# A change to a kernel

A Trainium2 kernel in raw Bass. Each change is traced through the code before it is run; then its result is given, and at the end why.

## The inputs

From the reference program:

~~~python
D_MODEL = 1024
BATCH = 1
SEQ = 512
DEPTH = 1
HEAD_DIM = 64
A_GROUPS = ((128, 1), (512, 4), (2048, 16))
A_HEADS = 4
B_Q_HEADS = 8
B_KV_HEADS = 2
B_GROUP = B_Q_HEADS // B_KV_HEADS
B_WINDOW = 128
C_HEADS = 4
X_HEADS = 4
MEM_LEN = 256
D_FF = -(-8 * D_MODEL // (3 * 256)) * 256
NUM_BUCKETS = 32
MAX_DISTANCE = 2048
BLOCK = 128
N_A_BIAS = len(A_GROUPS) * A_HEADS
N_BIAS_HEADS = N_A_BIAS + B_Q_HEADS
FGATE_BIAS = 3.0
NEG_INF = -1e30
LN_EPS = 1e-5
ALPHA = (2 * DEPTH) ** 0.25
BETA = (8 * DEPTH) ** -0.25
IN_SPLITS = (
    len(A_GROUPS) * A_HEADS * HEAD_DIM,
    len(A_GROUPS) * A_HEADS * HEAD_DIM,
    len(A_GROUPS) * A_HEADS * HEAD_DIM,
    B_Q_HEADS * HEAD_DIM,
    B_KV_HEADS * HEAD_DIM,
    B_KV_HEADS * HEAD_DIM,
    C_HEADS * HEAD_DIM,
    C_HEADS * HEAD_DIM,
    C_HEADS * HEAD_DIM,
    C_HEADS,
    3 * D_MODEL,
)
IN_WIDTH = sum(IN_SPLITS)
SPLIT_POINTS = [int(p) for p in np.cumsum(IN_SPLITS)[:-1]]
~~~

The reference program's inputs, by name, type and shape:

~~~text
x: float32 [1, 512, 1024]
mem: float32 [1, 256, 1024]
w_in: float32 [1, 1024, 6916]
b_in: float32 [1, 6916]
attn_sinks: float32 [1, 8]
w_branch_a: float32 [1, 256, 1024]
w_branch_b: float32 [1, 512, 1024]
w_branch_c: float32 [1, 256, 1024]
w_mix_out: float32 [1, 1024, 1024]
ln1_g: float32 [1, 1024]
ln1_b: float32 [1, 1024]
w_xq: float32 [1, 1024, 256]
w_xkv: float32 [1, 1024, 512]
w_xo: float32 [1, 256, 1024]
ln2_g: float32 [1, 1024]
ln2_b: float32 [1, 1024]
w_ffn_in: float32 [1, 1024, 5632]
w_ffn_out: float32 [1, 2816, 1024]
ln3_g: float32 [1, 1024]
ln3_b: float32 [1, 1024]
rel_bias: float32 [32, 20]
~~~

## The kernel

This version passes the check below. Parts that the changes do not touch are left out, as marked.

~~~python
from contextlib import ExitStack
import numpy as np
import concourse.bass as bass
from concourse import mybir
from concourse.alu_op_type import AluOpType as ALU
F32 = mybir.dt.float32
F32R = mybir.dt.float32r
BF16 = mybir.dt.bfloat16
ACT = mybir.ActivationFunctionType
P = 128
D = 1024
SEQ = 512
MEM = 256
DH = 64
KT = D // P
TT = SEQ // P
N_AH, N_G = 4, 3
N_BH, N_BKV, N_CH, N_XH = 8, 2, 4, 4
D_FF = 2816
# ... lines 20 to 23 left out
SCALE = DH ** -0.5
# ... lines 25 to 31 left out
VBC_N = 128 + 256 + 4
SEG1, SEG4, SEG16 = 3 * P - 1, 2 * P - 1, 2 * P - 1
SEG_N = SEG1 + SEG4 + SEG16
PT_SLOTS = 4
# ... lines 36 to 38 left out
LINE_PAD = 112
# ... lines 40 to 59 left out
T_QA, T_KA, T_KC, T_QB, T_N = 0, 6, 12, 16, 22
T_KB, T_QC, T_MASK, T_RECIP, T_WIDE = T_KA, T_KA + 2, T_KC + 2, T_QA + 2, T_QA + 4
# ... lines 62 to 65 left out
PQA = 6
# ... lines 67 to 75 stand in the diff
PO = PF + 2 * (D_FF // P)
P_END = PO + D_FF // P
N_PAIR = D // 256
# ... lines 79 to 84 left out
N_TAIL = 6
def band_at(t):
    return 0 if t == 0 else P + (t - 1) * 256
N_SELF = 12
N_GROUP_PAIRS = 22
C_AT = [0, 128, 384, 768]
C_SCORES_AT = [10, 12, 14, 16]
# ... lines 92 to 105 left out
        base, pair, part = 2048 * h, h - h % 2, h % 2
        even, odd = head_units(pair), head_units(pair + 1)
        banks = [even[2 * part], odd[2 * part], even[2 * part + 1], odd[2 * part + 1]]
        g0 = band_groups(base)
        groups = [(g0[0][0], g0[0][1], "A0", h, True, False), (g0[1][0], g0[1][1], "A0", h, False, True)]
        for at, kind, b0, first in ((1, "A1", 896, True), (3, "A2", 1408, False)):
# ... lines 112 to 114 left out
    for pair in range(N_BH // 2):
# ... lines 116 to 125 left out
        pair, at = h - h % 2, [2048 * h + a for a in C_AT]
# ... lines 127 to 149 left out
    order, split = [], PVBC
# ... lines 151 to 160 left out
        first = 2 * j - 7 if j < 8 else C_SCORES_AT[j - 8]
# ... lines 162 to 164 left out
def build_layer(nc, A, out):
    JOBS = make_jobs() + make_cross_jobs()
    SIDE = side_work(JOBS)
    N_JOB = len(JOBS)
    units_before, groups_before = [0], [0]
    for banks, groups, _ in JOBS:
# ... lines 171 to 179 left out
    group_list = []
    for j, (_, groups, _) in enumerate(JOBS):
# ... lines 182 to 188 left out
    acc_end, acc_of, acc_kind, acc_open = [], {}, [], {}
    for n, (j, g) in enumerate(group_list):
        kind, h, first, last = JOBS[j][1][g][2:]
# ... lines 192 to 199 left out
    N_ACC = len(acc_end)
    N_XACC = 2 * N_XH
    FIRST_X = N_ACC - N_XACC
# ... lines 203 to 211 stand in the diff
    w_xkv = A["w_xkv"][0].rearrange("(k p) n -> p k n", p=P)
# ... lines 213 to 219 left out
    with ExitStack() as ctx:
        def sem(name):
            return ctx.enter_context(nc.semaphore(name))
        def sb(name, shape, dt=F32, stack=None):
            return (stack or ctx).enter_context(nc.sbuf_tensor(name, shape, dt))
        sb("pad_base", [P, 96])
        raw = [sb(f"raw{i}", [P, 2048]) for i in range(2)]
        w_hi = [sb(f"w_hi{i}", [P, 1024], F32R) for i in range(2)]
        w_lo = [sb(f"w_lo{i}", [P, 1024], F32R) for i in range(2)]
        xt_hi = sb("xt_hi", [P, KT, SEQ], F32R)
        xt_lo = sb("xt_lo", [P, KT, SEQ], F32R)
        ident = sb("ident", [P, P])
# ... lines 232 to 244 left out
        psum_ = sb("psum_", [P, 64])
        rsum = sb("rsum", [P, 64])
# ... lines 247 to 261 left out
        sb("pad_line", [P, PAD_LINE])
# ... lines 263 to 268 stand in the diff
        with ExitStack() as st:
            qk = sb("qk", [P, T_N, SEQ], F32, st)
# ... lines 271 to 276 left out
            prob = sb("prob", [P, 4, 2048], F32, st)
# ... lines 278 to 295 left out
        PAD_V = TT * (768 + VBC_N) - KT * SEQ + LINE_PAD
        with ExitStack() as keep:
# ... lines 298 to 303 left out
            with ExitStack() as st:
                k_hi = sb("k_hi", [P, 2, 1024], F32R, st)
                k_lo = sb("k_lo", [P, 2, 1024], F32R, st)
                sb("pad_k", [P, 512], F32, st)
                with ExitStack() as st2:
# ... lines 309 to 311 left out
                    m_hi = sb("m_hi", [P, KT, SEQ], F32R, st2)
                    m_lo = sb("m_lo", [P, KT, SEQ], F32R, st2)
                with ExitStack() as st2:
# ... lines 315 to 331 stand in the diff
        ps = ctx.enter_context(nc.psum_tensor("ps", [P, 8, 512], F32))
        raw_in = [sem(f"raw_in{i}") for i in range(2)]
        first_in = sem("first_in")
        hi_done, lo_done, piece_done = sem("hi_done"), sem("lo_done"), sem("piece_done")
        x_in = [sem(f"x_in{t}") for t in range(TT)]
        mem_in, small_in, resid_in = sem("mem_in"), sem("small_in"), sem("resid_in")
        const_ready = sem("const_ready")
        turned, turn_hi, turn_lo = sem("turned"), sem("turn_hi"), sem("turn_lo")
        mem_turned, mem_hi, mem_lo = sem("mem_turned"), sem("mem_hi"), sem("mem_lo")
# ... lines 341 to 343 left out
        neg_ready, exp_done, rsum_ready = sem("neg_ready"), sem("exp_done"), sem("rsum_ready")
        prob_dve, prob_pool = sem("prob_dve"), sem("prob_pool")
        esink_done = sem("esink_done")
        pt_ps, pt_act, pt_dve, av_done = sem("pt_ps"), sem("pt_act"), sem("pt_dve"), sem("av_done")
        acc_act, acc_dve = sem("acc_act"), sem("acc_dve")
        recip_wide, recip_ps, recip_out = sem("recip_wide"), sem("recip_ps"), sem("recip_out")
        dve_step = sem("dve_step")
        pool_step = sem("pool_step")
        parts_ready, moved_ps, diff_ready, comb_exp = sem("parts_ready"), sem("moved_ps"), sem("diff_ready"), sem("comb_exp")
        fparts_ready, back_ps, factor_ready = sem("fparts_ready"), sem("back_ps"), sem("factor_ready")
        abs_ready, act_f, lparts_ready, cum_ps, cum_ready, cumt_ps, cumt_out = (
            sem("abs_ready"), sem("act_f"), sem("lparts_ready"), sem("cum_ps"), sem("cum_ready"), sem("cumt_ps"), sem("cumt_out"))
        o_hi_done, o_lo_done = sem("o_hi_done"), sem("o_lo_done")
        o_ab_hi, o_ab_lo = sem("o_ab_hi"), sem("o_ab_lo")
        sig_done, merged_even, merged_odd = sem("sig_done"), sem("merged_even"), sem("merged_odd")
        merge_step, ffn_step = sem("merge_step"), sem("ffn_step")
# ... lines 360 to 366 stand in the diff
            if kind == "X":
                return 48 + 8 * (t // 2) + 2 * h + t % 2
# ... lines 369 to 398 stand in the diff
        def pt_count(n):
            first_x = groups_before[N_SELF]
            if n >= first_x:
# ... lines 402 to 433 stand in the diff
                return p - 5
            return p - 1
        def raw_piece(p):
            hi, lo = split_slot(p)
# ... lines 438 to 441 left out
            if PVBC <= p < PQB:
                n = 2 * VBC_N
                return r[:, i * n:(i + 1) * n], hi[:, 0:n], lo[:, 0:n]
            if is_tile_piece(p):
                v = r[:, :].rearrange("p (k c) -> p k c", k=KT)[:, :, i * P:(i + 1) * P]
# ... lines 447 to 453 stand in the diff
            c = chunk_of(p)
            first = 2 * c if p <= PQB + 4 else 2 * c - 1
            return p - first, c % 2
        def last_piece(c):
            return 2 * c + 1 if c < 13 else 2 * c
        def chunk_loads(c):
            r = raw[c % 2]
            k8 = r[:, :].rearrange("p (k c) -> p k c", k=KT)
# ... lines 462 to 470 left out
            if p < PQB:
                k0 = 4 * (c - 9)
# ... lines 473 to 475 left out
            if c < 13:
                n0 = QB + 256 * (c - 11)
                return [(k8, w_in[:, :, n0:n0 + 256])]
            if c == 13:
                return [(r[:, 0:1024].rearrange("p (k c) -> p k c", k=KT), w_in[:, :, KB:KB + 128])]
# ... lines 481 to 493 stand in the diff
        CG, CM, CF, CO = 16, 32, 40, 40 + 2 * FF_PAIR
# ... lines 495 to 584 left out
        def _(pool):
# ... lines 586 to 615 left out
            def scale_probs(j):
                for v, f in scale_units(j):
                    pool.tensor_scalar(v, v, f, None, ALU.mult).then_inc(prob_pool, 1)
# ... lines 619 to 636 left out
            for m in range(N_OUT_AB):
# ... lines 638 to 641 left out
                pool.tensor_copy(o_hi[:, m, :], qk[:, OUT_TILES[m], :]).then_inc(o_ab_hi, 1)
# ... lines 643 to 650 stand in the diff
                pool.wait_ge(pool_step, steps)
                pool.tensor_tensor(rstd[:, t:t + 1], var[:, t:t + 1], half[:, 0:1], ALU.pow).then_inc(rstd_done, 1)
        @block.scalar
        def _(act):
            def split(p):
                c = chunk_of(p)
                if p == 0:
                    act.wait_ge(first_in, 16)
                else:
                    act.wait_ge(raw_in[c % 2], arrive_at[c])
                if p >= 2:
                    act.wait_ge(piece_done, slot_spent(p))
                src, hi, _ = raw_piece(p)
                act.copy(hi, src).then_inc(hi_done, 1)
# ... lines 665 to 685 left out
            def pt_drain(n):
                if pt_count(n)[0] is pt_act:
                    j, g = group_list[n]
                    act.wait_ge(pt_ps, n + 1)
                    if n >= PT_SLOTS:
# ... lines 691 to 697 stand in the diff
                act.copy(qk[half_, k // 2, :], ps[half_, acc_bank(2 * k), :]).then_inc(acc_act, 1)
            def recip_copy(k):
# ... lines 700 to 711 stand in the diff
                turn_drain(n, n)
                if n == 1:
                    split(0)
# ... lines 715 to 752 left out
            act.wait_ge(acc_dve, N_OUT)
# ... lines 754 to 757 left out
            def gate_iteration(i, last, first=False):
                for q in range(8):
# ... lines 760 to 766 stand in the diff
                        br, b = q // 2, q % 2
                        act.wait_ge(piece_done, i * 8 + (p + 1))
                        act.activation(sg[:, q, :], ps[:, q, :], ACT.Sigmoid,
                                       bias=bias_t[:, bass.ds(i * 2 + (30 + 8 * br + b), 1)]).then_inc(sig_done, 1)
            def gate_split(i, q, wrap):
# ... lines 772 to 777 left out
                act.wait_ge(piece_done, (i + wrap) * 8 + (p - 1))
                v = raw[slot][:, :].rearrange("p (k c) -> p k c", k=KT)[:, :, (q % 2) * P:(q % 2 + 1) * P]
                act.copy(w_hi[p % 2][:, :].rearrange("p (k c) -> p k c", k=KT), v).then_inc(hi_done, 1)
            gate_iteration(0, False, first=True)
# ... lines 782 to 792 stand in the diff
                if n:
                    act.wait_ge(sq_done, n)
                act.activation(squares[:, :], resid[:, t, :], ACT.Square, bias=neg_mean[:, t:t + 1],
                               accum_out=sq_sum[:, t:t + 1]).then_inc(sq_done, 1)
# ... lines 797 to 835 stand in the diff
            F_BASE = [arrive_at[CF - 2], arrive_at[CF - 1]]
            def ffn_split(i, q, wrap):
                p = PF + q
                slot = (q // 2) % 2
                act.wait_ge(raw_in[slot], (i + wrap) * 16 + (F_BASE[slot] + 16))
                act.wait_ge(piece_done, (i + wrap) * 4 + (p - 1))
# ... lines 842 to 863 left out
        def _(dve):
# ... lines 865 to 869 left out
            def f32(ap):
                return ap.bitcast(F32)
            def rest_of(p):
                dve.wait_ge(hi_done, p + 1)
                src, hi, lo = raw_piece(p)
                dve.tensor_tensor(lo, src, f32(hi), ALU.subtract).then_inc(lo_done, 1)
# ... lines 876 to 974 left out
            def scale_probs(j, part=slice(0, None)):
                for v, f in list(scale_units(j))[part]:
                    dve.tensor_scalar(v, v, f, None, ALU.mult).then_inc(prob_dve, 1)
            def pt_drain(n):
                if pt_count(n)[0] is pt_dve:
                    j, g = group_list[n]
                    dve.wait_ge(pt_ps, n + 1)
                    if n >= PT_SLOTS:
# ... lines 983 to 996 stand in the diff
                bank = acc_bank(2 * k)
                dve.wait_ge(av_done, acc_end[2 * k + 1] + 1)
                if kind == "A0":
                    dve.wait_ge(acc_act, k + 1)
                    half_ = slice(64 * (h % 2), 64 * (h % 2) + 64)
                    o = qk[half_, h // 2, :].rearrange("p (i s) -> p i s", s=4)
                    dve.tensor_tensor(o, ps[acc_half("A1", h), bank, :].rearrange("p (s i) -> p i s", s=4), o,
                                      ALU.add).then_inc(acc_dve, 1)
# ... lines 1005 to 1131 left out
            def gate_iteration(i, last):
                for q in range(8):
                    if 0 < q < 7:
                        gate_rest(i, q + 1, 0)
                    if q >= 6:
# ... lines 1137 to 1145 left out
                            dve.wait_ge(merge_step, step(0))
# ... lines 1147 to 1153 stand in the diff
                            merged_even if b == 0 else merged_odd, 1)
# ... lines 1155 to 1157 left out
                        dve.wait_ge(merged_even if b == 0 else merged_odd, i + 1)
# ... lines 1159 to 1163 left out
            gate_iteration(0, False)
# ... lines 1165 to 1175 stand in the diff
                        dve.wait_ge(rows_done, (2 * TT - 1) * (n // TT) + 2 * t + c + 1)
# ... lines 1177 to 1182 stand in the diff
            def norm_last(n):
# ... lines 1184 to 1192 left out
            def norm_out(n):
                t = n % TT
                v = resid[:, t, :]
                if t == 0:
                    dve.wait_ge(gb_in, 32 * (n // TT + 1))
                dve.wait_ge(sq_done, n + 1)
                link(dve.scalar_tensor_tensor(out=v, in0=v, scalar=neg_mean[:, t:t + 1], in1=gb[:, 0, :], op0=ALU.add, op1=ALU.mult))
                dve.wait_ge(rstd_done, n + 1)
                dve.scalar_tensor_tensor(out=v, in0=v, scalar=rstd[:, t:t + 1], in1=gb[:, 1, :], op0=ALU.mult,
                                         op1=ALU.add).then_inc(norm_done, 1)
# ... lines 1203 to 1282 stand in the diff
                p = PF + q
# ... lines 1284 to 1286 left out
                dve.tensor_tensor(w_lo[s][:, :].rearrange("p (k c) -> p k c", k=KT), v,
                                  f32(w_hi[s][:, :]).rearrange("p (k c) -> p k c", k=KT), ALU.subtract).then_inc(lo_done, 1)
# ... lines 1289 to 1323 left out
        def _(pe):
# ... lines 1325 to 1328 left out
            def tile_piece(p, bank, a_hi=xt_hi, a_lo=xt_lo, cols=slice(0, SEQ), at=0, signal=True):
                wh, wl = (w.rearrange("p (k c) -> p k c", k=KT) for w in split_slot(p))
                n = cols.stop - cols.start
                for k in range(KT):
                    ins = mm3(ps[:, bank, at:at + n], wh[:, k, :], wl[:, k, :], a_hi[:, k, cols], a_lo[:, k, cols],
                              k == 0, k == KT - 1)
                if signal:
                    ins.then_inc(piece_done, 1)
                return ins
# ... lines 1338 to 1445 left out
            def v_tile(kind, h, kb):
# ... lines 1447 to 1453 left out
                if kind == "C":
                    return vbc[:, kb, 128 + h * DH:128 + (h + 1) * DH]
                return vx[:, kb, h * DH:(h + 1) * DH]
# ... lines 1457 to 1471 stand in the diff
                pe.wait_ge(acc_dve, k)
                for t in range(TT):
# ... lines 1474 to 1479 stand in the diff
                    j, g = group_list[i]
# ... lines 1481 to 1489 stand in the diff
                    src = ptx if j >= N_SELF else pt
                    work.append([(ps[acc_half(kind, h), acc_bank(m), q0:q0 + cols], v_tile(kind, h, kb),
# ... lines 1492 to 1494 left out
                for x in range(max(len(a), len(b))):
                    for one in (a, b):
                        y = x - max(len(a), len(b)) + len(one)
                        if y >= 0:
                            dst, lhs, rhs, start, stop = one[y]
# ... lines 1500 to 1573 left out
            def gate_iteration(i, first=False):
# ... lines 1575 to 1587 left out
                for b in range(2):
# ... lines 1589 to 1599 left out
                    ins.then_inc(piece_done, 1)
# ... lines 1601 to 1603 left out
            def rows_part(p, k, t, n, a_hi, a_lo, start, stop):
                w_h, w_l = split_slot(p)
# ... lines 1606 to 1613 stand in the diff
                        if ready:
                            ready(k)
                        for n in range(2):
                            ins = rows_part(p0 + k, k, t, n, a_hi, a_lo, k == 0, k == n_k - 1)
# ... lines 1618 to 1624 stand in the diff
                            ins.then_inc(piece_done, 1)
                    if t < TT - 1 or n == 0:
                        ins.then_inc(rows_done, 1)
            def turn_tile(k, t):
                pe.wait_ge(norm_done, TT * (k - 1) + t + 1)
# ... lines 1630 to 1698 stand in the diff
                    pe.wait_ge(lo_done, PF + q + 1)
                    ins = tile_piece(PF + q, q, cols=slice(256 * half_t, 256 * half_t + 256), at=256 * half_t, signal=False)
                    if half_t == 1:
                        ins.then_inc(piece_done, 1)
# ... lines 1703 to 1729 left out
def v_piece_two(pe, p, w_hi, w_lo, x_hi, x_lo, ps, k0, tiles, place, mm3, pick):
    wh, wl = (w[p % 2][:, :].rearrange("p (k c) -> p k c", k=4) for w in (w_hi, w_lo))
    for kk in range(4):
        k = k0 + kk
        for t in tiles:
            bank, c0 = place(t)
            a_hi, a_lo = pick(x_hi, k, t), pick(x_lo, k, t)
            dst = ps[:, bank, c0:c0 + 256]
            first = k == 0 and c0 == 0
            pe.matmul(dst, a_hi, wh[:, kk, :], start=first, stop=False, skip_group_check=True)
            pe.matmul(dst, a_lo, wh[:, kk, :], start=False, stop=False, skip_group_check=True)
            ins = pe.matmul(dst, a_hi, wl[:, kk, :], start=False, stop=(k == KT - 1), skip_group_check=True)
    return ins
# ... lines 1743 to 1756 left out
~~~

## The check

Each version is built for the chip and then run in the instruction-level simulator with its race detector on. The run must end, and the outputs must be finite and agree with the reference within bounds. A version can fail by a data race, a semaphore race, a deadlock, NaN or inf, wrong values, a read of memory that it has not written, or a refusal by the build. The simulator fills memory that was never written with NaN and refuses most reads of bytes that still belong to an earlier tile. The race detector takes semaphore waits and drains, with what follows from them, as order. Queue order serves between TensorE's matmuls and transposes, except in the row-tile case below; on another engine it does not order a compute instruction's write after an earlier compute instruction's read, whatever the distance. It also counts as data races, when nothing orders them, two engines on one PSUM bank and 32-partition quadrant, reads included; two matmuls from different row tiles of one tiling mode into one bank and quadrant; and two Pool instructions in which different Q7 cores both read or both write the same 16 partitions, the cores being counted from each operand's start partition. A wait on an engine's compute instruction covers its earlier compute instructions. Most reads of SBUF or PSUM bytes last written under another tensor's name are refused, padding included.

## Change 1, to the kernel above

~~~diff
--- before.py
+++ after.py
@@ -67,9 +67,9 @@
 PVBC = 18
 PQB = 22
 PG = 31
-PM = 63
-PKX = 71
-PVX = 73
+PKX = 63
+PVX = 65
+PM = 67
 PXQ = 75
 PXO = 77
 PF = 79
@@ -203,9 +203,8 @@
     N_OUT = FIRST_X // 2
     out_begin = [min(n for n in acc_of if acc_of[n] == 2 * k) // 2 for k in range(N_OUT)]
     out_end = [max(acc_end[2 * k], acc_end[2 * k + 1]) // 2 for k in range(N_OUT)]
-    xaccs_ended = {n: [m for m in range(FIRST_X, N_ACC) if acc_end[m] in (n, n + 1)] for n in range(0, len(group_list), 2)}
     def acc_bank(m):
-        return 6 + (m if m >= FIRST_X else m // 2) % 2
+        return (4 if m >= FIRST_X else 6) + m // 2 % 2
     w_in = A["w_in"][0].rearrange("(k p) n -> p k n", p=P)
     w_mix = A["w_mix_out"][0].rearrange("(k p) n -> p k n", p=P)
     w_br = [A[f"w_branch_{x}"][0].rearrange("(k p) n -> p k n", p=P) for x in "abc"]
@@ -263,6 +262,11 @@
         with ExitStack() as st:
             memt_hi = sb("memt_hi", [P, KT, MEM], F32R, st)
             memt_lo = sb("memt_lo", [P, KT, MEM], F32R, st)
+        with ExitStack() as st:
+            qx = sb("qx", [P, 2, SEQ], F32, st)
+            zero = sb("zero", [P, 256], F32, st)
+            probx0 = sb("probx0", [P, 2048], F32, st)
+            xw = sb("xw", [P, 2, 2, P], F32, st)
         sa = sb("sa", [P, 2, 512])
         ht = sb("ht", [P, 512])
         sb("hold_mem", [P, 2 * KT * MEM - 3 * 512])
@@ -315,17 +319,17 @@
                     x_hi = sb("x_hi", [P, 4, 1024], F32R, st2)
                     sb("pad_x", [P, PAD_V], F32, st2)
                     x_lo = sb("x_lo", [P, 4, 1024], F32R, st2)
+                c_hi = sb("c_hi", [P, 4, 1024], F32R, st)
+                c_lo = sb("c_lo", [P, 4, 1024], F32R, st)
+                probx1 = sb("probx1", [P, 2048], F32, st)
+                ptx = sb("ptx", [P, PT_SLOTS, 512], F32, st)
+                xr = sb("xr", [P, 2, 256], F32, st)
+                xm = sb("xm", [P, 2, 256], F32, st)
+                sb("pad_c", [P, 4 * KT * SEQ + PAD_V - 8 * 1024 - 2048 - PT_SLOTS * 512 - 2 * 512 - 1024], F32, st)
+                ox_hi = sb("ox_hi", [P, 2, SEQ], F32R, st)
+                ox_lo = sb("ox_lo", [P, 2, SEQ], F32R, st)
                 kx = sb("kx", [P, N_XH // 2, MEM], F32, st)
                 vx = sb("vx", [P, 2, N_XH * DH], F32, st)
-                zero = sb("zero", [P, 256], F32, st)
-                c_hi = sb("c_hi", [P, 3, 1024], F32R, st)
-                c_lo = sb("c_lo", [P, 3, 1024], F32R, st)
-                sb("pad_c", [P, 2 * KT * SEQ + PAD_V - N_XH // 2 * MEM - 2 * N_XH * DH - 256 - 6 * 1024], F32, st)
-                qx = sb("qx", [P, 2, SEQ], F32, st)
-                probx = sb("probx", [P, 2, 2048], F32, st)
-                ptx = sb("ptx", [P, PT_SLOTS, 512], F32, st)
-                ox_hi = sb("ox_hi", [P, 2, SEQ], F32R, st)
-                ox_lo = sb("ox_lo", [P, 2, SEQ], F32R, st)
             with ExitStack() as st:
                 h_hi = sb("h_hi", [P, FF_T, SEQ], F32R, st)
                 h_lo = sb("h_lo", [P, FF_T, SEQ], F32R, st)
@@ -360,7 +364,7 @@
         rows_done, y_done, mean_done, sq_done, rstd_done, norm_done, gb_in = (
             sem("rows_done"), sem("y_done"), sem("mean_done"), sem("sq_done"), sem("rstd_done"), sem("norm_done"), sem("gb_in"))
         memkv_out, xq_ps, xq_out, zero_ready = sem("memkv_out"), sem("xq_ps"), sem("xq_out"), sem("zero_ready")
-        oxl_done = sem("oxl_done")
+        xm_done, ox_hi_done, oxl_done = sem("xm_done"), sem("ox_hi_done"), sem("oxl_done")
         silu_done, h_done = sem("silu_done"), sem("h_done")
         stored = sem("stored")
         def stat_col(kind, h, t):
@@ -369,30 +373,31 @@
             return {"B": 0, "C": 32}[kind] + h * TT + t
         POOL_SCALES = (1, 3)
         def prob_at(kind, at, cols):
-            return (probx if kind == "X" else prob)[:, at // 2048, at % 2048:at % 2048 + cols]
+            if kind == "X":
+                return (probx0, probx1)[at // 2048][:, at % 2048:at % 2048 + cols]
+            return prob[:, at // 2048, at % 2048:at % 2048 + cols]
         def scale_units(j):
             for kind, h, t, _, cols, at in JOBS[j][2]:
                 if kind == "A0":
                     f = factor[:, t, 0, h:h + 1]
-                elif kind in ("A1", "A2"):
+                else:
                     f = factor_s[:, 0 if kind == "A1" else 1, t, h:h + 1]
-                else:
-                    n = stat_col(kind, h, t)
-                    f = rsum[:, n:n + 1]
                 yield prob_at(kind, at, cols), f
         def scaled_before(j):
-            scaled = [k for k in range(N_JOB) if k < N_AH or k >= N_SELF]
-            return sum(len(JOBS[k][2]) for k in scaled if k <= j and (k in POOL_SCALES) == (j in POOL_SCALES))
+            return sum(len(JOBS[k][2]) for k in range(j + 1) if (k in POOL_SCALES) == (j in POOL_SCALES))
         def scaled_for(j, g):
-            read = (3, 8, 8, 12)[g] if j < N_AH else 2 * (g + 1)
-            after = len(JOBS[j][2]) - read
+            after = len(JOBS[j][2]) - (3, 8, 8, 12)[g]
             return scaled_before(j) - after
         def exps_of(j):
             return units_before[(j | 1) + 1 if JOBS[j][1][0][2] == "C" else j + 1]
+        X_RECIP = 5
         RECIP_AT = [n + 1 for n in out_begin[N_AH:]]
         SUMS_AT = {j: 2 * j - 4 if j < 8 else C_SCORES_AT[j - 7] + 1 for j in [4, 5, 6, 7, 8, 10]}
         def score_bank(j, b):
-            return b
+            return b + 4 if j == N_SELF + 1 else b
+        def turn_bank(n):
+            j, g = group_list[n]
+            return score_bank(j, g) if j >= N_SELF else 4 + n % 2
         def acc_half(kind, h):
             i = (h + (kind in ("A1", "A2"))) % 2
             return slice(64 * i, 64 * i + 64)
@@ -402,32 +407,22 @@
                 return pt_act, (first_x + 1) // 2 + n - first_x + 1
             return (pt_act, pt_dve)[n % 2], n // 2 + 1
         def split_slot(p):
-            for first, n, hi, lo in ((PM + 2, 4, x_hi, x_lo), (PKX, 2, k_hi, k_lo), (PXQ, 3, c_hi, c_lo), (PXO + 1, 1, k_hi, k_lo)):
+            for first, n, hi, lo in ((PM + 2, 4, x_hi, x_lo), (PXQ, 2, k_hi, k_lo), (PXO, 2, c_hi, c_lo)):
                 if first <= p < first + n:
                     return hi[:, p - first, :], lo[:, p - first, :]
             if PF + 2 <= p < PF + 4:
-                return c_hi[:, PF + 3 - p, :], c_lo[:, PF + 3 - p, :]
+                return c_hi[:, p - PF, :], c_lo[:, p - PF, :]
             if PO + FF_T - N_TAIL <= p < PO + FF_T - 2:
                 i = 2 * (p - (PO + FF_T - N_TAIL))
                 return (x[:, i:i + 2, :].rearrange("p k c -> p (k c)") for x in (xt_hi, xt_lo))
             return w_hi[p % 2][:, :], w_lo[p % 2][:, :]
         def slot_spent(p):
-            if PM + 2 <= p < PM + 6:
-                return PM
-            if PM + 6 <= p < PM + 8:
+            if PM + 2 <= p < PM + 6 or PXQ <= p < PXO:
+                return PKX
+            if PM + 6 <= p < PM + 8 or PF <= p < PF + 2:
                 return p - 5
-            if PKX <= p < PVX:
-                return PM
-            if PVX <= p < PXQ:
-                return p - 3
-            if PXQ <= p < PXO + 1:
-                return PM + 8
-            if p == PXO + 1:
-                return PKX + 1
-            if PF <= p < PF + 2:
-                return p - 5
-            if PF + 2 <= p < PF + 4:
-                return PXQ + 2
+            if PXO <= p < PF or PF + 2 <= p < PF + 4:
+                return PM + KT
             if PO + FF_T - N_TAIL <= p < PO + FF_T - 2:
                 return PO
             if PO + FF_T - 2 <= p:
@@ -447,7 +442,7 @@
                 return v, hi[:, :].rearrange("p (k c) -> p k c", k=KT), lo[:, :].rearrange("p (k c) -> p k c", k=KT)
             return r[:, i * 1024:(i + 1) * 1024], hi[:, :], lo[:, :]
         def is_tile_piece(p):
-            return PQA <= p < PVBC or PQB <= p < PM or PKX <= p < PVX or PXQ <= p < PXO or PF <= p < PO
+            return PQA <= p < PVBC or PQB <= p < PVX or PXQ <= p < PXO or PF <= p < PO
         def chunk_of(p):
             return p // 2 if p < PQB + 4 else (PQB + 4) // 2 if p == PQB + 4 else (p + 1) // 2
         def piece_place(p):
@@ -481,13 +476,13 @@
             if c < 16:
                 n0 = QC + 256 * (c - 14)
                 return [(k8, w_in[:, :, n0:n0 + 256])]
-            if PM <= p < PKX:
-                k0 = 2 * (c - 32)
-                return [(r[:, :].rearrange("p (k c) -> p k c", k=2), w_mix[:, k0:k0 + 2, :])]
             if p < PVX:
                 return [(k8, w_xkv[:, :, 0:256])]
+            if p < PM:
+                return [(k8, w_xkv[:, :, 256:512])]
             if p < PXQ:
-                return [(k8, w_xkv[:, :, 256:512])]
+                k0 = 2 * (c - 34)
+                return [(r[:, :].rearrange("p (k c) -> p k c", k=2), w_mix[:, k0:k0 + 2, :])]
             if p < PXO:
                 return [(k8, w_xq[:, :, :])]
             return [(r[:, :].rearrange("p (k c) -> p k c", k=2), w_xo[:, :, :])]
@@ -643,8 +638,19 @@
                 pool.wait_ge(o_ab_hi, m + 1)
                 pool.tensor_tensor(o_lo[:, m, :], qk[:, OUT_TILES[m], :], o_hi[:, m, :].bitcast(F32),
                                    ALU.subtract).then_inc(o_ab_lo, 1)
+            def widen_cross(half_t):
+                c = stat_col("X", 0, 2 * half_t)
+                pool.wait_ge(rsum_ready, N_OUT - N_AH + half_t + 1)
+                if half_t:
+                    pool.wait_ge(recip_ps, N_OUT - N_AH + 1)
+                for i in range(2):
+                    pair = rsum[:, c + 4 * i:c + 4 * i + 4].rearrange("p (h t) -> p t h", t=2)
+                    pool.tensor_copy(xw[:, i, :, :].rearrange("p t (h d) -> p t h d", h=2),
+                                     pair.unsqueeze(3).to_broadcast([P, 2, 2, DH])).then_inc(recip_wide, 1)
             for n in range(3 * TT):
                 t = n % TT
+                if n in (TT - 1, TT + 1):
+                    widen_cross(0 if n < TT else 1)
                 pool.wait_ge(sq_done, n + 1)
                 pool.tensor_scalar(var[:, t:t + 1], sq_sum[:, t:t + 1], 1.0 / D, LN_EPS, ALU.mult, ALU.add).then_inc(pool_step, 1)
                 steps += 1
@@ -691,7 +697,7 @@
                         act.wait_ge(av_done, n - PT_SLOTS + 1)
                     w = P * len(JOBS[j][1][g][0])
                     dst = ptx if j >= N_SELF else pt
-                    act.copy(dst[:, n % PT_SLOTS, 0:w], ps[:, 4 + n % 2, 0:w]).then_inc(pt_act, 1)
+                    act.copy(dst[:, n % PT_SLOTS, 0:w], ps[:, turn_bank(n), 0:w]).then_inc(pt_act, 1)
             def first_part(k):
                 act.wait_ge(av_done, acc_end[2 * k] + 1)
                 half_ = acc_half("A0", k)
@@ -700,12 +706,6 @@
                 act.wait_ge(recip_ps, k - N_AH + 1)
                 act.wait_ge(acc_dve, k - 1)
                 act.copy(qk[:, T_RECIP + k % 2, :], ps[:, acc_bank(2 * k + 2), :]).then_inc(recip_out, 1)
-            def cross_hi(m):
-                _, h, j = acc_kind[m]
-                half_ = slice(64 * (h % 2), 64 * (h % 2) + 64)
-                act.wait_ge(av_done, acc_end[m] + 1)
-                q0 = 256 * (j - N_SELF)
-                act.copy(ox_hi[half_, h // 2, q0:q0 + 256], ps[half_, acc_bank(m), 0:256]).then_inc(acc_act, 1)
             act.wait_ge(const_ready, 1)
             act.copy(esink[:, 0:1], ident[:, 0:1])
             for n in range(2 * TT):
@@ -760,7 +760,7 @@
                     p = PG + q
                     np_, wrap = (p + 1, 0) if q < 7 else (PG, 1)
                     if last and q == 7:
-                        split(PM)
+                        split(PKX)
                     elif not (first and q == 0):
                         gate_split(i, np_ - PG, wrap)
                     if q < 6:
@@ -782,11 +782,11 @@
             with act.Fori(1, N_PAIR - 1) as i:
                 gate_iteration(i, False)
             gate_iteration(N_PAIR - 1, True)
-            for p in range(PM + 1, PM + 8):
+            for p in range(PKX + 1, PXQ):
                 split(p)
             act.wait_ge(merge_step, 2 * N_PAIR * 6)
-            split(PKX)
-            split(PKX + 1)
+            split(PXQ)
+            split(PXQ + 1)
             def square(n):
                 t = n % TT
                 act.wait_ge(mean_done, n + 1)
@@ -797,39 +797,47 @@
             def turn_tile(k, t):
                 for hf in range(2):
                     turn_drain(2 * t + hf, 2 * TT * k + 2 * t + hf)
+            gx = groups_before[N_SELF]
+            def cross_turned(half_t):
+                for h in range(N_XH):
+                    pt_drain(gx + N_XH * half_t + h)
+                act.wait_ge(recip_ps, N_OUT - N_AH + half_t + 1)
+                if half_t:
+                    act.wait_ge(xm_done, 2)
+                act.copy(xr[:, :, :].rearrange("p i c -> p (i c)"), ps[:, X_RECIP, :]).then_inc(recip_out, 1)
+            def cross_hi(k):
+                act.wait_ge(xm_done, k + 1)
+                q0 = 256 * (k // 2)
+                act.copy(ox_hi[:, k % 2, q0:q0 + 256], xm[:, k % 2, :]).then_inc(ox_hi_done, 1)
             square(0)
             square(1)
             turn_tile(1, 0)
             square(2)
             turn_tile(1, 1)
-            square(3)
-            turn_tile(1, 2)
-            for p in range(PVX, PXO + 2):
-                split(p)
-            turn_tile(1, 3)
             for h in range(N_XH):
                 exps(N_SELF, h)
+            turn_tile(1, 2)
+            square(3)
+            cross_turned(0)
+            split(PXO)
+            cross_hi(0)
+            split(PXO + 1)
+            cross_hi(1)
+            turn_tile(1, 3)
             split(PF)
-            gx = groups_before[N_SELF]
+            split(PF + 1)
+            square(TT)
             for h in range(N_XH):
                 exps(N_SELF + 1, h)
-                if h == 0:
-                    split(PF + 1)
-                if h >= 1:
-                    pt_drain(gx + h - 1)
-            for n in range(gx, groups_before[N_JOB] + 1, 2):
-                for m in xaccs_ended[n - 2] if n > gx else []:
-                    cross_hi(m)
-                for nn in (n + 2, n + 3):
-                    if gx + 3 <= nn < groups_before[N_JOB]:
-                        pt_drain(nn)
-            square(TT)
             square(TT + 1)
             turn_tile(2, 0)
+            cross_turned(1)
+            split(PF + 2)
+            cross_hi(2)
+            split(PF + 3)
+            cross_hi(3)
             turn_tile(2, 1)
             square(TT + 2)
-            split(PF + 2)
-            split(PF + 3)
             square(TT + 3)
             turn_tile(2, 2)
             turn_tile(2, 3)
@@ -983,14 +991,18 @@
                         dve.wait_ge(av_done, n - PT_SLOTS + 1)
                     w = P * len(JOBS[j][1][g][0])
                     dst = ptx if j >= N_SELF else pt
-                    dve.tensor_copy(dst[:, n % PT_SLOTS, 0:w], ps[:, 4 + n % 2, 0:w]).then_inc(pt_dve, 1)
-            def cross_lo(m):
-                _, h, j = acc_kind[m]
-                half_ = slice(64 * (h % 2), 64 * (h % 2) + 64)
-                dve.wait_ge(acc_act, N_AH + m - FIRST_X + 1)
-                q0 = 256 * (j - N_SELF)
-                cols = slice(q0, q0 + 256)
-                dve.tensor_tensor(ox_lo[half_, h // 2, cols], ps[half_, acc_bank(m), 0:256], f32(ox_hi[half_, h // 2, cols]),
+                    dve.tensor_copy(dst[:, n % PT_SLOTS, 0:w], ps[:, turn_bank(n), 0:w]).then_inc(pt_dve, 1)
+            def cross_out(k):
+                if k % 2 == 0:
+                    dve.wait_ge(recip_out, N_OUT - N_AH + k // 2 + 1)
+                dve.wait_ge(av_done, acc_end[FIRST_X + 2 * k + 1] + 1)
+                if k >= 2:
+                    dve.wait_ge(oxl_done, k - 1)
+                dve.tensor_tensor(xm[:, k % 2, :], ps[:, acc_bank(FIRST_X + 2 * k), 0:256], xr[:, k % 2, :], ALU.mult).then_inc(xm_done, 1)
+            def cross_lo(k):
+                dve.wait_ge(ox_hi_done, k + 1)
+                q0 = 256 * (k // 2)
+                dve.tensor_tensor(ox_lo[:, k % 2, q0:q0 + 256], xm[:, k % 2, :], f32(ox_hi[:, k % 2, q0:q0 + 256]),
                                   ALU.subtract).then_inc(oxl_done, 1)
             def out_drain(k):
                 kind, h, _ = acc_kind[2 * k]
@@ -1147,7 +1159,7 @@
                         dve.tensor_tensor(mt[:, 0, :], ps[:, banks[0], :], sg[:, b, :], ALU.mult).then_inc(merge_step, 1)
                         dve.tensor_tensor(mt[:, 1, :], ps[:, banks[1], :], sg[:, 2 + b, :], ALU.mult).then_inc(merge_step, 1)
                         if last:
-                            rest_of(PM + b)
+                            rest_of(PKX + b)
                         else:
                             gate_rest(i, b, 1)
                         dve.tensor_tensor(mt[:, 2, :], ps[:, banks[2], :], sg[:, 4 + b, :], ALU.mult).then_inc(
@@ -1165,11 +1177,11 @@
             with dve.Fori(1, N_PAIR - 1) as i:
                 gate_iteration(i, False)
             gate_iteration(N_PAIR - 1, True)
-            def norm_sums(n):
+            def norm_sums(n, halves=(0, 1)):
                 t = n % TT
                 if n == 0:
                     dve.wait_ge(resid_in, 16)
-                for c in range(2):
+                for c in halves:
                     if (t, c) == (TT - 1, 1):
                         dve.wait_ge(piece_done, (PM + KT, PXO + 2, P_END)[n // TT])
                     else:
@@ -1177,6 +1189,8 @@
                     v = resid[:, t, c * 512:(c + 1) * 512]
                     dve.scalar_tensor_tensor(out=v, in0=v, scalar=ALPHA, in1=ps[:, 2 * t + c, :], op0=ALU.mult, op1=ALU.add,
                                              accum_out=row_sum[:, t, c:c + 1]).then_inc(y_done, 1)
+                if halves[-1] == 0:
+                    return
                 dve.wait_ge(y_done, 2 * n + 2)
                 dve.tensor_scalar(neg_mean[:, t:t + 1], row_sum[:, t, 0:1], row_sum[:, t, 1:2], -1.0 / D, ALU.add,
                                   ALU.mult).then_inc(mean_done, 1)
@@ -1203,80 +1217,77 @@
             def turn_tile(k, t):
                 for hf in range(2):
                     turn_drain(2 * t + hf, 2 * TT * k + 2 * t + hf)
-            for p in range(PM + 2, PKX + 2):
+            def memory_key_out(n):
+                dve.wait_ge(piece_done, PKX + n + 1)
+                dve.tensor_copy(kx[:, n, :], ps[:, 4 + n, 0:MEM]).then_inc(memkv_out, 1)
+            def queries_out(q0, cols, bank, count, spent=None):
+                for n in range(2):
+                    if spent is None:
+                        dve.wait_ge(xq_ps, count + n + 1)
+                    else:
+                        dve.wait_ge(piece_done, spent + n + 1)
+                    dve.tensor_scalar(qx[:, n, q0:q0 + cols], ps[:, bank + n, 0:cols], SCALE, None, ALU.mult).then_inc(xq_out, 1)
+            def cross_sums(half_t):
+                c = stat_col("X", 0, 2 * half_t)
+                dve.wait_ge(exp_done, units_before[N_SELF + half_t + 1])
+                dve.reciprocal(rsum[:, c:c + 8], psum_[:, c:c + 8]).then_inc(rsum_ready, 1)
+            memory_key_out(0)
+            rest_of(PVX)
+            memory_key_out(1)
+            rest_of(PVX + 1)
+            rest_of(PM)
+            dve.wait_ge(piece_done, PVX + 2)
+            dve.tensor_copy(vx[:, :, :], ps[:, 6, :].rearrange("p (m c) -> p m c", m=2)).then_inc(memkv_out, 1)
+            for p in range(PM + 1, PXO):
                 rest_of(p)
+            dve.memset(zero[:, :], 0.0).then_inc(zero_ready, 1)
             norm_sums(0)
             norm_out(0)
             norm_sums(1)
             norm_out(1)
             turn_tile(1, 0)
             norm_sums(2)
+            turn_tile(1, 1)
             norm_out(2)
-            turn_tile(1, 1)
-            norm_sums(3)
-            norm_out(3)
-            rest_of(PVX)
-            turn_tile(1, 2)
-            rest_of(PVX + 1)
-            dve.memset(zero[:, :], 0.0).then_inc(zero_ready, 1)
-            for n in range(2):
-                dve.wait_ge(piece_done, PKX + n + 1)
-                dve.tensor_copy(kx[:, n, :], ps[:, n, 0:MEM]).then_inc(memkv_out, 1)
-                rest_of(PXQ + n)
-            dve.wait_ge(piece_done, PVX + 2)
-            dve.tensor_copy(vx[:, :, :], ps[:, 2, :].rearrange("p (m c) -> p m c", m=2)).then_inc(memkv_out, 1)
-            rest_of(PXO)
-            rest_of(PXO + 1)
-            def queries_out(half_t):
-                for n in range(2):
-                    if half_t == 0:
-                        dve.wait_ge(xq_ps, n + 1)
-                    else:
-                        dve.wait_ge(piece_done, PXQ + n + 1)
-                    dve.tensor_scalar(qx[:, n, 256 * half_t:256 * half_t + 256], ps[:, 4 + 2 * half_t + n, 0:256], SCALE, None,
-                                      ALU.mult).then_inc(xq_out, 1)
-            def head_scaled(j, h):
-                c = stat_col("X", h, 2 * (j - N_SELF))
-                dve.wait_ge(exp_done, units_before[j] + 2 * (h + 1))
-                dve.reciprocal(rsum[:, c:c + 2], psum_[:, c:c + 2]).then_inc(rsum_ready, 1)
-                dve.wait_ge(rsum_ready, N_OUT - N_AH + N_XH * (j - N_SELF) + h + 1)
-                scale_probs(j, slice(2 * h, 2 * h + 2))
-            queries_out(0)
-            turn_tile(1, 3)
+            norm_sums(3, (0,))
+            queries_out(0, 256, 0, 0)
             dve.wait_ge(zero_ready, 1)
             for h in range(N_XH):
                 scores_out(N_SELF, [h])
-                if h >= 2:
-                    head_scaled(N_SELF, h - 2)
-            head_scaled(N_SELF, 2)
-            head_scaled(N_SELF, 3)
-            queries_out(1)
+            norm_sums(3, (1,))
+            cross_sums(0)
+            turn_tile(1, 2)
+            norm_out(3)
+            queries_out(256, P, 6, 2)
+            cross_out(0)
+            rest_of(PXO)
+            cross_out(1)
+            cross_lo(0)
+            rest_of(PXO + 1)
+            cross_lo(1)
+            turn_tile(1, 3)
             rest_of(PF)
+            norm_sums(TT)
+            rest_of(PF + 1)
+            queries_out(384, P, 6, 4, PXQ)
+            norm_out(TT)
             for h in range(N_XH):
                 scores_out(N_SELF + 1, [h])
-                if h >= 2:
-                    head_scaled(N_SELF + 1, h - 2)
-            head_scaled(N_SELF + 1, 2)
-            head_scaled(N_SELF + 1, 3)
-            x_accs = range(N_ACC - N_XACC, N_ACC)
-            for m in x_accs[0:6]:
-                cross_lo(m)
-                if m == x_accs[1]:
-                    rest_of(PF + 1)
-            norm_sums(TT)
-            cross_lo(x_accs[6])
-            cross_lo(x_accs[7])
             norm_sums(TT + 1)
-            norm_out(TT)
+            cross_sums(1)
+            turn_tile(2, 0)
             norm_out(TT + 1)
-            turn_tile(2, 0)
+            cross_out(2)
+            rest_of(PF + 2)
+            cross_out(3)
+            cross_lo(2)
+            rest_of(PF + 3)
+            cross_lo(3)
+            turn_tile(2, 1)
             norm_sums(TT + 2)
-            turn_tile(2, 1)
+            norm_out(TT + 2)
             norm_sums(TT + 3)
-            rest_of(PF + 2)
-            norm_out(TT + 2)
             norm_out(TT + 3)
-            rest_of(PF + 3)
             turn_tile(2, 2)
             turn_tile(2, 3)
             def ffn_rest(i, q, wrap):
@@ -1457,15 +1468,17 @@
             def turn_probs(n):
                 j, g = group_list[n]
                 offs = JOBS[j][1][g][0]
-                if N_AH <= j < N_SELF:
+                if j >= N_SELF:
+                    pe.wait_ge(exp_done, units_before[j] + 2 * (g + 1))
+                elif j >= N_AH:
                     pe.wait_ge(exp_done, exps_of(j))
                 else:
                     pe.wait_ge(prob_pool if j in POOL_SCALES else prob_dve, scaled_for(j, g))
-                if n >= 2:
+                if n >= 2 and j < N_SELF:
                     pe.wait_ge(*pt_count(n - 2))
                 kind = JOBS[j][1][g][2]
                 for c, at in enumerate(offs):
-                    ins = pe.transpose(ps[:, 4 + n % 2, c * P:(c + 1) * P], prob_at(kind, at, P), ident[:, :])
+                    ins = pe.transpose(ps[:, turn_bank(n), c * P:(c + 1) * P], prob_at(kind, at, P), ident[:, :])
                 ins.then_inc(pt_ps, 1)
             def turn_recip(k):
                 pe.wait_ge(recip_wide, k - N_AH + 1)
@@ -1474,6 +1487,12 @@
                     cols = slice(t * P, (t + 1) * P)
                     ins = pe.transpose(ps[:, acc_bank(2 * k + 2), cols], qk[:, T_WIDE + k % 2, cols], ident[:, :])
                 ins.then_inc(recip_ps, 1)
+            def turn_recip_cross(half_t):
+                pe.wait_ge(recip_wide, N_OUT - N_AH + 2 * half_t + 2)
+                for i in range(2):
+                    for t in range(2):
+                        ins = pe.transpose(ps[:, X_RECIP, 256 * i + P * t:256 * i + P * t + P], xw[:, i, t, :], ident[:, :])
+                ins.then_inc(recip_ps, 1)
             def times_v(n):
                 work = []
                 for i in (n, n + 1):
@@ -1481,9 +1500,7 @@
                     _, products, kind, h, first, last = JOBS[j][1][g]
                     m = acc_of[i]
                     pe.wait_ge(*pt_count(i))
-                    if first and m >= FIRST_X + 2:
-                        pe.wait_ge(oxl_done, m - 2 - FIRST_X + 1)
-                    elif first and 4 <= m < FIRST_X:
+                    if first and 4 <= m < FIRST_X:
                         pe.wait_ge(acc_dve, m // 2 - 1)
                         if m // 2 > N_AH:
                             pe.wait_ge(recip_out, m // 2 - N_AH)
@@ -1606,8 +1623,8 @@
                 cols = slice(n * 512, (n + 1) * 512)
                 rows = slice(t * P, (t + 1) * P)
                 return mm3(ps[:, 2 * t + n, :], a_hi[:, k, rows], a_lo[:, k, rows], w_h[:, cols], w_l[:, cols], start, stop)
-            def rows_tail(p0, n_k, n_tail, t, a_hi, a_lo, ready=None):
-                ks = range(n_k - n_tail, n_k)
+            def rows_tail(p0, n_k, n_tail, t, a_hi, a_lo, ready=None, halves=(0, 1), part=slice(0, None)):
+                ks = range(n_k - n_tail, n_k)[part]
                 if t == 0:
                     for k in ks:
                         pe.wait_ge(lo_done, p0 + k + 1)
@@ -1618,7 +1635,7 @@
                             if k == n_k - 1:
                                 ins.then_inc(rows_done, 1)
                     return
-                for n in range(2):
+                for n in halves:
                     for k in ks:
                         ins = rows_part(p0 + k, k, t, n, a_hi, a_lo, k == 0, k == n_k - 1)
                         if t == TT - 1 and n == 1:
@@ -1630,69 +1647,80 @@
                 pe.wait_ge(y_done, 2 * (TT * (k - 1) + t + 1))
                 for ins in turn(resid, t, 2 * t):
                     ins.then_inc(turned, 1)
+            pe.wait_ge(mem_lo, 4)
+            pe.wait_ge(sig_done, N_PAIR * 6)
+            for n in range(2):
+                pe.wait_ge(lo_done, PKX + n + 1)
+                tile_piece(PKX + n, 4 + n, memt_hi, memt_lo, slice(0, MEM))
+            pe.wait_ge(merged_even, N_PAIR)
+            for n in range(2):
+                pe.wait_ge(lo_done, PVX + n + 1)
+                v_piece_two(pe, PVX + n, w_hi, w_lo, memt_hi, memt_lo, ps, 4 * n, range(2), lambda t: (6, 256 * t), mm3, natural).then_inc(piece_done, 1)
             pe.wait_ge(merge_step, 12)
-            for pair in ((2, 3), (0, 1)):
+            pe.wait_ge(merged_odd, N_PAIR)
+            for pair in ((0, 1), (2, 3)):
                 if pair[0] == 2:
-                    pe.wait_ge(sig_done, N_PAIR * 6)
-                    pe.wait_ge(merged_even, N_PAIR)
-                else:
-                    pe.wait_ge(merged_odd, N_PAIR)
+                    pe.wait_ge(memkv_out, 3)
                 for k in range(2):
                     pe.wait_ge(lo_done, PM + k + 1)
                     for t in pair:
                         for n in range(2):
                             ins = rows_part(PM + k, k, t, n, m_hi, m_lo, k == 0, False)
-                    if pair[0] == 0:
+                    if pair[0] == 2:
                         ins.then_inc(piece_done, 1)
             rows_tail(PM, KT, N_TAIL, 0, m_hi, m_lo, lambda k: pe.wait_ge(merge_step, 6 * (k + 1)))
             rows_tail(PM, KT, N_TAIL, 1, m_hi, m_lo)
             turn_tile(1, 0)
             rows_tail(PM, KT, N_TAIL, 2, m_hi, m_lo)
             turn_tile(1, 1)
-            rows_tail(PM, KT, N_TAIL, 3, m_hi, m_lo)
-            turn_tile(1, 2)
-            pe.wait_ge(mem_lo, 4)
-            pe.wait_ge(turn_lo, 2 * TT + 2)
-            for n in range(2):
-                pe.wait_ge(lo_done, PKX + n + 1)
-                tile_piece(PKX + n, n, memt_hi, memt_lo, slice(0, MEM))
-            pe.wait_ge(turn_lo, 2 * TT + 4)
-            for n in range(2):
-                pe.wait_ge(lo_done, PVX + n + 1)
-                v_piece_two(pe, PVX + n, w_hi, w_lo, memt_hi, memt_lo, ps, 4 * n, range(2), lambda t: (2, 256 * t), mm3, natural).then_inc(piece_done, 1)
-            def queries(half_t):
+            rows_tail(PM, KT, N_TAIL, 3, m_hi, m_lo, halves=(0,))
+            def queries(q0, cols, bank, last=False):
                 for n in range(2):
                     pe.wait_ge(lo_done, PXQ + n + 1)
-                    ins = tile_piece(PXQ + n, 4 + 2 * half_t + n, cols=slice(256 * half_t, 256 * half_t + 256), signal=False)
-                    ins.then_inc(xq_ps if half_t == 0 else piece_done, 1)
+                    ins = tile_piece(PXQ + n, bank + n, cols=slice(q0, q0 + cols), signal=False)
+                    ins.then_inc(piece_done if last else xq_ps, 1)
+            def cross(half_t):
+                g0 = gx + N_XH * half_t
+                for h in range(N_XH):
+                    turn_probs(g0 + h)
+            gx = groups_before[N_SELF]
+            pe.wait_ge(turn_lo, 2 * TT + 4)
+            queries(0, 256, 0)
+            rows_tail(PM, KT, N_TAIL, 3, m_hi, m_lo, halves=(1,), part=slice(0, 2))
+            pe.wait_ge(xq_out, 2)
+            scores(N_SELF)
+            rows_tail(PM, KT, N_TAIL, 3, m_hi, m_lo, halves=(1,), part=slice(2, None))
+            turn_tile(1, 2)
+            cross(0)
             pe.wait_ge(turn_lo, 2 * TT + 6)
-            queries(0)
+            turn_recip_cross(0)
+            pe.wait_ge(y_done, 2 * TT)
+            queries(256, P, 6)
+            times_v(gx)
+            pe.wait_ge(recip_out, N_OUT - N_AH + 1)
+            times_v(gx + 2)
+            pe.wait_ge(xq_out, 4)
             turn_tile(1, 3)
-            pe.wait_ge(xq_out, 2)
-            pe.wait_ge(memkv_out, 3)
-            scores(N_SELF)
+            pe.wait_ge(oxl_done, 2)
+            rows_tail(PXO, 2, 2, 0, ox_hi, ox_lo)
             pe.wait_ge(turn_lo, 2 * TT + 8)
-            queries(1)
-            pe.wait_ge(xq_out, 4)
+            queries(384, P, 6, last=True)
+            rows_tail(PXO, 2, 2, 1, ox_hi, ox_lo, halves=(0,))
+            pe.wait_ge(xm_done, 2)
+            pe.wait_ge(xq_out, 6)
             scores(N_SELF + 1)
-            gx, g_end = groups_before[N_SELF], groups_before[N_JOB]
-            turn_probs(gx)
-            turn_probs(gx + 1)
-            for n in range(gx, g_end, 2):
-                if n + 2 < g_end:
-                    turn_probs(n + 2)
-                    turn_probs(n + 3)
-                times_v(n)
-                if n == gx + 4:
-                    pe.wait_ge(oxl_done, N_XH)
-                    pe.wait_ge(neg_ready, units_before[N_JOB])
-                    rows_tail(PXO, 2, 2, 0, ox_hi, ox_lo)
-            rows_tail(PXO, 2, 2, 1, ox_hi, ox_lo)
-            pe.wait_ge(oxl_done, 2 * N_XH)
+            rows_tail(PXO, 2, 2, 1, ox_hi, ox_lo, halves=(1,))
+            turn_tile(2, 0)
+            cross(1)
+            pe.wait_ge(pt_act, pt_count(gx + N_XH + 1)[1])
+            turn_recip_cross(1)
+            times_v(gx + N_XH)
+            pe.wait_ge(recip_out, N_OUT - N_AH + 2)
+            times_v(gx + N_XH + 2)
+            turn_tile(2, 1)
+            pe.wait_ge(oxl_done, 4)
             rows_tail(PXO, 2, 2, 2, ox_hi, ox_lo)
-            turn_tile(2, 0)
             rows_tail(PXO, 2, 2, 3, ox_hi, ox_lo)
-            turn_tile(2, 1)
             for half_t in range(2):
                 pe.wait_ge(turn_lo, 4 * TT + 4 * (half_t + 1))
                 for q in range(4):
~~~

### Trace

1. Hunks in order.
- Piece numbers become PKX=63, PVX=65, PM=67; PXQ=75, PXO=77 and PF=79 stay.
- `acc_bank` for X becomes banks 4/5; `xaccs_ended` goes.
- SBUF: qx, zero, probx0, xw go over memt; c_hi/c_lo get 4 slots; probx1, ptx, xr, xm, ox and kx/vx are laid anew.
- Semaphores `xm_done` and `ox_hi_done` are new.
- `prob_at`, `scale_units`, `scaled_*`, `score_bank`, `turn_bank`, `split_slot`, `slot_spent`, `is_tile_piece` and `chunk_loads` change.
- Pool gets `widen_cross`. ACT, DVE and PE get a new order, normalising after P·V instead of before.

2. Chunks. `chunk_of(63)`=32, of 65 is 33, of 67 is 34, of 75 is 38, of 77 is 39, of 79 is 40 = CF. `k0 = 2 * (c - 34)` gives 0, 2, 4, 6 for chunks 34 to 37. PVX and PM are contiguous halves and PKX is a tile piece, which matches `is_tile_piece`. ACT splits 63..74, 75, 76, 77, 78, 79, 80, 81, 82; DVE's `rest_of` runs the same sequence, so `hi_done >= p+1` and `lo_done` keep their meaning.

3. Split slots. Is c_hi, which starts where x_hi does, overwritten while PM+2..PM+5 are live? PXQ goes to k_hi, not to c_hi. PXO, PF+2 and PF+3 use c_hi after piece_done 75 (`return PM + KT`). Pieces 73 and 74 wait for 68 and 69, the ends of 67 and 68 in w_hi of the same parity. 79 and 80 wait for 74 and 75. Nothing is overwritten live.

4. piece_done order on PE: keys 64, 65; values 66, 67; PM and PM+1 in pair (2,3) 68, 69; tile 3 half 1 with `slice(0, 2)` 70, 71, the rest 72..75; last queries 76, 77; PXO tile 3 78, 79. `rows_done` gets 7 per product, since half 0 of tile 3 alone signals there. DVE waits 75 and 79. The counts agree.

5. Start banks. Keys write 4, 5 after `sig_done`; values write bank 6 after `merged_even`. Which banks the even merge reads is in left-out lines, so banks 4 and 5 cannot be settled from print; the old code took 4..7 after both waits. Pair (0,1) follows `merged_odd`, and pair (2,3) waits memkv_out 3, which covers reads of 4, 5 and 6. In the value piece, `start` only at c0==0 clears the bank once, so column 256 overwrites first: legal by the PSUM page's bit rule.

6. Memory placement. memt is 4096 columns; qx 1024 + zero 256 + probx0 2048 + xw 512 = 3840. The first DVE write there, `zero`, follows DVE's wait for piece_done 67, the last memt product. sa and ht over qx/probx0 come with the FFN, whose matmuls follow all cross reads on PE. In the other region ox_hi starts at 16384+PAD_V-1024 and ends at 16384+PAD_V; kx starts 1024 later. The printed formula suggests m_lo ends at 16384+PAD_V, which leaves kx and vx clear of it; lines 309 to 311, which place m_hi, are left out. ptx, xr, xm, ox and probx1 are written only after pt_ps, recip_ps or later PE results, and these follow all rows of PM. The region grows 1024 columns (4 KiB); the SBUF total cannot be formed.

7. Cross half 0, PE. `queries(0, 256, 0)` waits turn_lo 12: tiles 0, 1 turned, banks 0..3 free. scores(N_SELF) in 0..3 waits xq_out 2; kx is ready by memkv_out 3. `turn_tile(1, 2)` uses 4, 5 after y_done 6. `turn_probs(gx+h)` overwrites bank h after exp_done of both units of that head. Then turn_lo 14 frees 4, 5, and `turn_recip_cross(0)` writes bank 5 after recip_wide 8 (base 6, Pool adds 2). y_done 8 frees 6, 7 for the queries of tile 2.

8. Does bank 5 carry both reciprocals and an accumulator? N_OUT=10 and FIRST_X=20, so m=20,21 use bank 4, m=22,23 bank 5, m=24,25 bank 4, m=26,27 bank 5. `times_v(gx + 2)` waits recip_out 7, ACT's copy into xr. Each pair of heads lies on partitions 0-63 and 64-127, so the zero regions are separate. The removed oxl wait is replaced: scores(N_SELF+1), the first later writer of 4 and 5, waits xm_done 2.

9. Layout of the factors. stat_col gives 48+8·half+2h+t; `"p (h t) -> p t h"` from c+4i gives heads 2i, 2i+1. xw[:, i, t, :] turned lands head dims on partitions and queries at 256i+128t, as xr[:, i, :]. `cross_out` has one PSUM input and one SBUF input. Pool touches SBUF only. Unnormalised probabilities times 1/sum afterwards is the same value.

10. Buffer reuse. xm[k%2] for k=2 waits oxl_done 1, which follows ox_hi_done 1, so both readers are done. xr half 1 waits xm_done 2. xw half 1 waits recip_ps 7. ptx slot for gx+4 waits av_done gx+1.

11. Deadlock over half 0? DVE: queries_out, scores_out, norm_sums(3,(1,)), cross_sums(0), turn_tile(1,2), norm_out(3). PE issues scores, then the tile-3 rest, then turn_tile(1,2), cross(0). ACT: exps, turn_tile(1,2), square(3), cross_turned(0). Pool runs widen_cross(0) before n=3, and norm_out(3) needs rstd 4 after it; rsum_ready 7 comes before norm_out(3) on DVE. No ring. Then cross_out/rest/cross_lo interleave with split/cross_hi in matching order.

12. Half 1. PE waits xq_out 4, turns tile 3 into 6, 7, waits oxl_done 2, runs PXO tile 0 into 0, 1 (already drained by pt_act), then turn_lo 16 and the last queries in 6, 7. DVE norm_sums(4) waits rows_done 8, 9, then queries_out on piece_done 76, 77, giving xq_out 6. Scores use 4..7. turn_tile(2,0) needs norm_done 5 and y_done 10, both before `cross_sums(1)` on DVE. Pool's widen_cross(1) stands before n=5; norm_out(4) needs only rstd 5, and norm_out(5) follows cross_sums(1). Bank 5 takes reciprocals after the drain of gx+5, and `times_v(gx+6)` waits recip_out 8. Rows tile 2 in 4, 5 wait oxl_done 4. Banks 6, 7 were drained before times_v(gx+6).

13. Scaling code: `scaled_for` is reached only for j < 4 now, where the sum is unchanged; `acc_act` has no printed wait on cross counts left.

14. Weighing. No printed line gives a fault. The riskiest new access is bank 5, shared by probabilities, reciprocals and accumulators; `pe.wait_ge(pt_act, ...)` and the recip_out waits close it. Open are the merge banks against the early keys, the hidden m_hi placement and the SBUF total. The forecast is that it passes.

Verdict before the run: it passes the check (chance of passing: 77 in 100).

### Result

The version failed with a data race.

~~~text
PsumBankConflict: PSUM bank conflict (core 0): PE WRITE(ps) and the earlier Activation READ(ps) both use PSUM bank 4, partitions 0-31, and nothing orders them: the earlier instruction is Activation instruction #184 and engine PE is only synchronized with Activation instructions through #183.
Prior Instruction I-845 : ACT TensorCopy wait:S[av_done]>=39 out=[dt.float32@pt_set+1024:[[2048, 128], [1, 256]]] in=[dt.float32@ps_set+2048:[[4096, 128], [1, 256]]]  update:S[pt_act]++1
Current Instruction I-4158 :  PE Matmult wait:S[acc_dve]>=9 out=[dt.float32@ps_set+2048:[[4096, 128], [1, 128]]] in=[dt.float32@ident_set:[[128, 128], [1, 128]], dt.float32@qk_set+2560:[[11264, 128], [1, 128]]] start_tensor_calc=True stop_tensor_calc=True is_transpose=True tile_size=(128, 128) tile_position=(0, 0) 
~~~

## Trying a fix

The PE write is a transpose into `ps_set+2048`, bank 4, from `qk_set+2560`, tile 5 = `T_WIDE + 1`; with its wait `acc_dve>=9` it is `turn_recip(9)`. The earlier ACT read, ending in `pt_act`, is a probability drain of bank 4. `turn_recip` names its bank `acc_bank(2 * k + 2)`: for k=9 that is m=20, which equals FIRST_X. It used to give bank 6. The changed `acc_bank` returns 4 at FIRST_X, so the last self-attention reciprocal lands in a turning bank, whose latest ACT copy `acc_dve` >= 9 does not cover. `recip_copy` has the same index. This repair keeps both on the other self accumulator bank; `acc_bank(2 * k - 2)` has the same parity and stays below FIRST_X, and the cross banks remain 4 and 5.

~~~diff
--- before.py
+++ after.py
@@ -706,5 +706,5 @@
                 act.wait_ge(recip_ps, k - N_AH + 1)
                 act.wait_ge(acc_dve, k - 1)
-                act.copy(qk[:, T_RECIP + k % 2, :], ps[:, acc_bank(2 * k + 2), :]).then_inc(recip_out, 1)
+                act.copy(qk[:, T_RECIP + k % 2, :], ps[:, acc_bank(2 * k - 2), :]).then_inc(recip_out, 1)
             act.wait_ge(const_ready, 1)
             act.copy(esink[:, 0:1], ident[:, 0:1])
@@ -1486,5 +1486,5 @@
                 for t in range(TT):
                     cols = slice(t * P, (t + 1) * P)
-                    ins = pe.transpose(ps[:, acc_bank(2 * k + 2), cols], qk[:, T_WIDE + k % 2, cols], ident[:, :])
+                    ins = pe.transpose(ps[:, acc_bank(2 * k - 2), cols], qk[:, T_WIDE + k % 2, cols], ident[:, :])
                 ins.then_inc(recip_ps, 1)
             def turn_recip_cross(half_t):
~~~

For k=4 to 8 the bank stays as it was; for k=9 it returns to 6, whose pair k=8 was drained by `acc_dve` 9, the wait that PE already makes. ACT reads the same bank, and no count or space changes. The risk is a fault that this early stop hid: the keys in banks 4 and 5 before `merged_even`, whose merge banks are not printed, or the new cross order. The recounted cross waits hold, so passing is the likelier end. Chance of passing: 77 in 100.

The patched version passed the check.

The run confirms the bank index as the fault and shows no second one under the race detector, in the merge banks or the new cross order either; the patched version was not run on a chip. The patch cures the fault: both calls take the bank of pair k - 1, which `acc_dve` >= k frees. It adds no wait and gives up no part of the change, and no further printed call needs mending.

## Why change 1 failed

The rule is that a wait frees a bank only if the bank's earlier accesses are ordered before the increments that the wait counts, directly or through other waits. `acc_dve` >= k says that accumulator pair k - 1 has been drained, so it frees bank 6 + (k + 1) % 2. It does not cover ACT's latest copy from turning bank 4, which counts in `pt_act`: the message has PE ordered only behind ACT instruction #183, and the copy is #184. That copy is `pt_drain(42)`: its wait is 42 - 4 + 1 = 39, and its bank is 4 + 42 % 2 = 4.

Before the change, the cross branch gave 6 + 20 % 2 = 6 at k = 9, the same bank as the self branch gives for that parity, so passing the threshold did no harm.

The PSUM page of the Trainium skill says that a PE write meeting a ScalarE read on one bank and quadrant raises PSUM_COLLISION and mostly gives the reader wrong data. The transpose could also replace probabilities not yet copied. A chip would be exposed to both; this was not run.

The trace in hindsight. The fault sits in the hunk that changes `acc_bank`. Step 8 evaluated it only for accumulators: "m=20,21 use bank 4, m=22,23 bank 5". It had N_OUT = 10 and FIRST_X = 20 in hand, but left out the callers that pass a shifted index, `recip_copy` and `turn_recip`. With k running to N_OUT - 1 = 9, one substitution in `acc_bank(2 * k + 2)` reaches the threshold.

Step 13 went over the self-attention code but looked only at scaling and `acc_act`. Step 14's "No printed line gives a fault" is therefore false. Its choice of bank 5 as the riskiest place concerned the cross half, while the conflict was in bank 4 at the end of self-attention.

To carry over. When a bank-choosing function with a threshold is edited, evaluate it at every call, including those that pass a shifted index such as `2 * k + 2`. At the last trip, check that the caller's waits, with what follows from them, free the bank now returned.
